# A change to a kernel

A Trainium2 kernel in Tile. Each change is traced through the code before it is run; then its result is given, and at the end why.

## The inputs

From the reference program:

~~~python
D_MODEL = 1024
BATCH = 1
SEQ = 256
DEPTH = 1
CHUNK = 64
N_META = 16
EPS = 1e-6
DN_HEADS = 8
DN_HEAD_DIM = 128
DN_QK = DN_HEADS * DN_HEAD_DIM
DN_V = DN_HEADS * DN_HEAD_DIM
CONV_WIDTH = 4
GLA_HEADS = 4
GLA_KEY_DIM = 128
GLA_VAL_DIM = 256
GLA_QK = GLA_HEADS * GLA_KEY_DIM
GLA_V = GLA_HEADS * GLA_VAL_DIM
GLA_RANK = 16
GLA_TAU = 16.0
N_GROUPS = 8
EXPERTS_PER_GROUP = 8
N_EXPERTS = N_GROUPS * EXPERTS_PER_GROUP
TOP_K = 2
D_EXPERT = 512
MOE_BLOCK = 256
IN_SPLITS = (DN_QK, DN_QK, DN_V, DN_V, DN_HEADS, DN_HEADS,
             GLA_QK, GLA_QK, GLA_V, GLA_V, GLA_RANK, D_MODEL, D_MODEL)
D_IN = sum(IN_SPLITS)
kernel_name = 'streaming_hybrid_deltanet_gla_hmoe'
_drawn_inputs = setup_inputs
def setup_inputs(seed: int = 0) -> dict:
    key = jax.random.key(seed)
    ks = jax.random.split(key, 24)
    def nrm(k, shape, scale):
        return jax.random.normal(k, shape, jnp.float32) * scale
    def gain(k, shape):
        return 1.0 + 0.05 * jax.random.normal(k, shape, jnp.float32)
    dt = jnp.exp(jax.random.uniform(ks[5], (DEPTH, DN_HEADS), jnp.float32,
                                    minval=float(np.log(1e-3)), maxval=float(np.log(1e-1))))
    return {
        'x': nrm(ks[0], (BATCH, SEQ, D_MODEL), 1.0),
        'meta_tokens': nrm(ks[1], (N_META, D_MODEL), 1.0),
        'norm_mix': gain(ks[2], (DEPTH, D_MODEL)),
        'w_in': nrm(ks[3], (DEPTH, D_MODEL, D_IN), D_MODEL ** -0.5),
        'conv_dn': nrm(ks[4], (DEPTH, CONV_WIDTH, DN_QK * 2 + DN_V), CONV_WIDTH ** -0.5),
        'a_log': jnp.log(jax.random.uniform(ks[6], (DEPTH, DN_HEADS), jnp.float32, minval=1.0, maxval=16.0)),
        'dt_bias': dt + jnp.log(-jnp.expm1(-dt)),
        'norm_head_dn': gain(ks[7], (DEPTH, DN_HEAD_DIM)),
        'w_proj_dn': nrm(ks[8], (DEPTH, DN_V, D_MODEL), DN_V ** -0.5),
        'w_alpha': nrm(ks[9], (DEPTH, GLA_RANK, GLA_QK), GLA_RANK ** -0.5),
        'b_alpha': nrm(ks[10], (DEPTH, GLA_QK), 0.1),
        'norm_head_gla': gain(ks[11], (DEPTH, GLA_VAL_DIM)),
        'w_proj_gla': nrm(ks[12], (DEPTH, GLA_V, D_MODEL), GLA_V ** -0.5),
        'w_out': nrm(ks[13], (DEPTH, D_MODEL, D_MODEL), D_MODEL ** -0.5),
        'norm_ffn': gain(ks[14], (DEPTH, D_MODEL)),
        'w_group': nrm(ks[15], (DEPTH, D_MODEL, N_GROUPS), D_MODEL ** -0.5),
        'b_group': nrm(ks[16], (DEPTH, N_GROUPS), 0.01),
        'w_router': nrm(ks[17], (DEPTH, D_MODEL, N_EXPERTS), D_MODEL ** -0.5),
        'b_router': nrm(ks[18], (DEPTH, N_EXPERTS), 0.01),
        'w1': nrm(ks[19], (DEPTH, N_EXPERTS, D_MODEL, D_EXPERT), D_MODEL ** -0.5),
        'w3': nrm(ks[20], (DEPTH, N_EXPERTS, D_MODEL, D_EXPERT), D_MODEL ** -0.5),
        'w2': nrm(ks[21], (DEPTH, N_EXPERTS, D_EXPERT, D_MODEL), D_EXPERT ** -0.5),
        'norm_final': gain(ks[22], (D_MODEL,)),
    }
def setup_inputs(seed=0):
    import zlib
    import numpy as np
    out = dict(_drawn_inputs(seed))
    spreads = {}
    factors = {'b_group': 5.026, 'b_router': 13.187, 'norm_head_gla': 2.69}
    for name, (base, spread) in spreads.items():
        noise = np.random.default_rng([zlib.crc32(name.encode()), seed]).standard_normal(out[name].shape)
        drawn = base * np.exp(spread * noise) if base else spread * noise
        out[name] = __import__('jax').numpy.asarray(drawn.astype(out[name].dtype))
    for name, factor in factors.items():
        out[name] = (out[name] * factor).astype(out[name].dtype)
    return out
~~~

## The kernel

This version passes the check below. Parts that the changes do not touch are left out, as marked.

~~~python
import math
from contextlib import ExitStack
import numpy as np
import concourse.bass as bass
import concourse.tile as tile
from concourse import mybir
from concourse.bass import ds
F32 = mybir.dt.float32
F32R = mybir.dt.float32r
BF16 = mybir.dt.bfloat16
I32 = mybir.dt.int32
AF = mybir.ActivationFunctionType
ALU = mybir.AluOpType
AX = mybir.AxisListType
PSUM = bass.MemoryType.PSUM
P = 128
D = 1024
KT = D // P
NX = 256
NM = 16
T = NX + NM
EPS = 1e-6
NEG = -30000.0
NE = 64
CAP = 32
ITEMS = 16
O_Q, O_K, O_V, O_Z, O_A, O_B = 0, 1024, 2048, 3072, 4096, 4104
# ... lines 28 to 32 left out
    def put(name, a):
        full = np.zeros((P, a.shape[1]), np.float32)
        full[:a.shape[0]] = a
        where[name] = (sum(c.shape[1] for c in cols), a.shape[1])
        cols.append(full)
# ... lines 38 to 47 left out
    put("negm", np.where((j // 32 == i // 32) & (j <= i) & (j % 32 < NM) & (i % 32 < NM), 0.0, NEG))
    put("blk8", (j // 8 == i // 8) * 1.0)
    put("mod8", (j % 8 == np.arange(8)[None, :]) * 1.0)
    put("blk8c", (j % 32 // 8 == np.arange(32)[None, :] // 8) * 1.0)
    for s in (8, 16, 32):
        put(f"lvl{s}", ((j // (2 * s) == i // (2 * s)) & (j % (2 * s) < s) & (i % (2 * s) >= s)) * 1.0)
    t = np.arange(32)[:, None]
    put("trirep", ((t <= i % 32) & (t < NM)) * 1.0)
    put("identrep", (t == i % 32) * 1.0)
    put("metaones", (t < NM) * np.ones((32, P)))
    put("metatri", ((t <= np.arange(32)[None, :]) & (t < NM)) * 1.0)
    put("diag", (j // 32 == np.arange(4)[None, :]) * 1.0)
    put("cmask", (j % 32 < NM) * 1.0)
    cuts.append(sum(c.shape[1] for c in cols))
    put("slots", np.broadcast_to(1.0 + np.arange(P) % CAP, (P, P)))
    put("wt8s", np.broadcast_to((8.0 - np.arange(8)) / 128, (P, 8)))
    put("wt8", np.broadcast_to(8.0 - np.arange(8), (P, 8)))
    put("steps", np.broadcast_to(32.0 * np.arange(1, 8), (P, 7)))
    put("icode", np.broadcast_to((np.arange(64)[:, None] * 8 + np.arange(1, 8)[None, :] + 1).reshape(1, 448), (P, 448)))
    put("ecode", np.broadcast_to(256.0 * np.arange(64), (P, 64)))
    return np.concatenate(cols, 1).astype(np.float32), where, cuts
CONSTS, CW, (CUT0, CUT1, CUT2) = const_array()
class Stop(Exception):
    pass
def build(tc, a, dbg=None, stop=None):
    nc = tc.nc
    V, S, G, PE = nc.vector, nc.scalar, nc.gpsimd, nc.tensor
    ctx = ExitStack()
    with ctx:
        _body(tc, a, dbg, stop, ctx, nc, V, S, G, PE)
def _body(tc, a, dbg, stop, ctx, nc, V, S, G, PE):
    def tap(name, ap):
        if dbg is not None and name in dbg:
            nc.sync.dma_start(dbg[name], ap)
    def stt(out, in0, scalar, in1, op0, op1, **kw):
        return V.scalar_tensor_tensor(out, in0, scalar, in1, op0=op0, op1=op1, **kw)
    def ts(out, in0, s1, s2, op0, op1=None, eng=None, **kw):
        e = eng or V
        if op1 is None:
            e.tensor_scalar(out, in0, s1, None, op0=op0, **kw)
        else:
            e.tensor_scalar(out, in0, s1, s2, op0=op0, op1=op1, **kw)
    def tt(out, in0, in1, op, eng=None):
        return (eng or V).tensor_tensor(out, in0, in1, op)
    def act(out, in_, func=AF.Copy, **kw):
        return S.activation(out, in_, func, **kw)
    def mm(out, lhsT, rhs, start=True, stop=True, **kw):
        return PE.matmul(out, lhsT, rhs, start=start, stop=stop, **kw)
    const = ctx.enter_context(tc.tile_pool(name="const", bufs=1))
    keep = ctx.enter_context(tc.tile_pool(name="keep", bufs=1))
    h = keep.tile([P, 2, D], F32, name="h")
    zero = keep.tile([P, P], BF16, name="zero")
    V.memset(zero, 0.0)
    xv = a["x"].rearrange("b (t p) d -> p (b t) d", p=P)
    late = ctx.enter_context(tc.tile_pool(name="late", bufs=1, reuse_waits="tile"))
    first = late.tile([P, 4 * D], F32, name="lateA")
    xm, xs = first[:NM, 0:D], first[:, D:4 * D].rearrange("p (i d) -> p i d", i=3)
    wsp = late.tile([P, KT, P], F32, name="lateB")
    c1 = const.tile([P, CUT1], F32, name="c1")
    nc.sync.dma_start(xm, a["meta_tokens"])
    nc.sync.dma_start(h[:, 0], xv[:, 0])
    nc.sync.dma_start(c1[:, 0:CUT0], a["consts"][:, 0:CUT0])
    nc.sync.dma_start(h[:, 1], xv[:, 1])
    ctile = [(c1, 0, CUT1)]
    def C(name, rows=P):
        o, n = CW[name]
        for t, lo, hi in ctile:
            if lo <= o < hi:
                return t[:rows, o - lo:o - lo + n]
    ident, ones = C("ident"), C("ones")
    def power(out, x, name):
        n, w = x.shape
        G.tensor_tensor(out, x, C(name, n)[:, :w], ALU.pow)
    w1v = a["w1"][0].rearrange("e (p k) f -> e p k f", p=P)
    w3v = a["w3"][0].rearrange("e (p k) f -> e p k f", p=P)
    w2v = a["w2"][0].rearrange("e (j p) d -> e p j d", p=P)
    nload, slab_dma, gathered, gather_after, lead = [0], [None], [None], [None], [None]
    def after(cell):
        return tc.issue_after(cell[0].ins) if cell[0] is not None else ExitStack()
    ring_free, ring = [], {}
    def ring_add(pool, *names):
        ring_free.extend((pool, n) for n in names)
    def ring_half(n):
        e, part, hf = n // 6, n // 2 % 3, n % 2
        if hf == 0:
            slot = ring_free.pop(0)
            ring[e, part] = (slot[0].tile([P, 4096], F32, name=slot[1], bufs=1), slot)
        t = ring[e, part][0]
        if part < 2:
            to, src = t.rearrange("p (w k f) -> p w k f", w=2, k=4)[:, hf], (w1v, w3v)[hf][e, :, 4 * part:4 * part + 4]
        elif e < NE - 1:
            to, src = t.rearrange("p (j d) -> p j d", j=4)[:, 2 * hf:2 * hf + 2], w2v[e, :, 2 * hf:2 * hf + 2]
        else:
            hs = slice(512 * hf, 512 * hf + 512)
            to, src = t.rearrange("p (j d) -> p j d", j=4)[:, :, hs], w2v[e, :, :, hs]
        with after(slab_dma):
            nc.sync.dma_start(to, src)
    def ring_more(n=6 * NE):
        while n and nload[0] < 6 * NE and (nload[0] % 2 or ring_free):
            ring_half(nload[0])
            nload[0] += 1
            n -= 1
    def ring_take(e, part):
        t, slot = ring.pop((e, part))
        ring_free.append(slot)
        return t
    mx = ExitStack()
    acts = mx.enter_context(tc.tile_pool(name="acts", bufs=1))
    lateC = late.tile([P, 4096], F32, name="lateC")
    lateD = late.tile([P, 4096], F32R, name="lateD")
    used = [0]
    def partC(n):
        used[0] += n
        assert used[0] <= 4096
        return lateC[:, used[0] - n:used[0]]
    cm = partC(CUT2 - CUT1)
    ctile.append((cm, CUT1, CUT2))
    small = acts.tile([P, 3 + 96 + 16 + 8], F32, name="small")
    nc.sync.dma_start(small, a["small"])
    convw = small[:, 3:99]
    tri = C("tri")
    wp = mx.enter_context(tc.tile_pool(name="wp", bufs=1))
    mr = ExitStack()
    xhl = mr.enter_context(tc.tile_pool(name="xhl", bufs=1, side="right"))
    wk = mr.enter_context(tc.tile_pool(name="wk", bufs=2, side="right"))
    pip = mx.enter_context(tc.tile_pool(name="pip", bufs=2, space=PSUM))
    pch = mx.enter_context(tc.tile_pool(name="pch", bufs=6, space=PSUM))
    warm = pip.tile([P, T], F32, name="ip")
    for _ in range(WARM):
        mm(warm[:, 0:P], zero, zero)
    def ps(n=0):
        return pch.tile([P, 512], F32, name=f"ch{n}", bufs=CH[n])
    def wt(shape, name, bufs=2, dt=F32):
        return wk.tile(shape, dt, name=name, bufs=bufs)
    slot_of = dict(kt="a", vr="b", dec="c", B="d", QK="e", Bs="f", Vv="g", Vt="i", x6="j", o="c", rr="f", qs="i", vt="j", vk="d",
                   mk4="a", mv4="b", mkm="c", mdd="e", mB="d", mvr="a", mvt="b", mj="y", lat="a",
                   gbs="a", gvt="b", gvm="c", gE="d", gkx="e", gkd="f", gkm="g", gS1="i", gS2="j", go="a", gj="y")
    def lane(n):
        def f(shape, name, bufs=None, dt=F32):
            if name in slot_of:
                return wk.tile(shape, dt, name=f"lane{n}{slot_of[name]}", bufs=1)
            return wk.tile(shape, dt, name=f"{name}_{n}", bufs=1)
        f.n = n
        f.ps = lambda: pch.tile([P, 512], F32, name=f"ch{n}", bufs=CH[n])
        return f
    def small_lane(n):
        def f(shape, name, bufs=None, dt=F32):
            if name in slot_of:
                i = "abcdefgijy".index(slot_of[name])
                t = glf[:, 4 + i // 2] if i < 8 else dnf[:, 6 + i // 2 % 2]
                t = t[:, i % 2 * P:i % 2 * P + P]
                return t[:, None, :] if len(shape) == 3 else t
            return wk.tile(shape, dt, name=f"{name}_{n}", bufs=1)
        f.n = n
        f.ps = lambda: pch.tile([P, 512], F32, name=f"ch{n}", bufs=CH[n])
        return f
    lanes = [lane(0), lane(1), small_lane(2)]
    slabs = []
    units = []
    def add_units(src, off, n, mov, names):
        for i in range(n):
            units.append(dict(name=names(i), slab=len(slabs), mov=mov))
            slabs.append((src, 0, KT, off + i * P, P))
    slab_tile, slab_done, s_out, ring_due = {}, [0], [1000], [0]
    def slab_load(s):
        while slab_done[0] <= s and slab_done[0] < len(slabs):
            i = slab_done[0]
            src, k0, kn, off, n = slabs[i]
            j = i % SLABS
            t = wp.tile([P, kn, n], F32, name=f"slab{j}")
            slab_dma[0] = nc.sync.dma_start(t, src.rearrange("(k p) c -> p k c", p=P)[:, k0:k0 + kn, off:off + n])
            slab_tile[i] = t
            slab_done[0] += 1
            ring_due[0] += PACE[i >= s_out[0]]
            while ring_due[0] >= 1:
                ring_more(1)
                ring_due[0] -= 1
    wsplit = {}
    def parts(key, k):
        j = key % 3
        if j == 2:
            return [wp.tile([P, k, 1024 // k], F32R, name=x) for x in ("wh", "wl")]
        return [lateD[:, o:o + 1024].rearrange("p (k c) -> p k c", k=k) for o in (2048 * j, 2048 * j + 1024)]
    def split(src_ap, n, key, eng):
        wh, wl = parts(key, KT)
        act(wh[:, :, :n], src_ap)
        tt(wl[:, :, :n], src_ap, wh[:, :, :n].bitcast(F32), ALU.subtract, eng=eng)
        wsplit[key] = (wh, wl)
    def prep(u):
        d = units[u]
        if "slab" not in d:
            split(wsp, P, u, V)
            return
        slab_load(d["slab"] + SLABS - 2)
        split(slab_tile[d["slab"]], P, u, V)
    xh = xhl.tile([P, KT, T], F32R, name="xh")
    xl = xhl.tile([P, KT, T], F32R, name="xl")
    w_in = a["w_in"][0]
    G.memset(wsp, 0.0)
    wiv = w_in.rearrange("(k p) c -> p k c", p=P)
    full = slice(0, T)
    xtok = slice(NM, T)
    def gla_units(kind, i):
        if kind == "q":
            add_units(w_in, O_GQ + i * 256, 2, xtok, lambda j: ("gq", 2 * i + j))
        elif kind == "k":
            add_units(w_in, O_GK + i * 256, 2, full, lambda j: ("gk", 2 * i + j))
        elif kind == "v":
            add_units(w_in, O_GV + i * 256, 2, full, lambda j: ("gv", i, j))
        else:
            add_units(w_in, O_R + i * 256, 2, xtok, lambda j: ("r", i, j))
    def dn_units(kind, i):
        off, mov = dict(k=(O_K, full), v=(O_V, full), q=(O_Q, slice(NM - 4, T)), z=(O_Z, xtok))[kind]
        add_units(w_in, off + i * 256, 2, mov, lambda j: (kind, 2 * i + j))
    for w in ORDER.split():
        if w == "s":
            units.append(dict(name=("s", 0), mov=full))
        elif w[0] == "g":
            gla_units(w[1], int(w[2]))
        else:
            dn_units(w[0], int(w[1]))
    add_units(w_in, O_G1, 8, xtok, lambda i: ("g1", i))
    add_units(w_in, O_G2, 8, xtok, lambda i: ("g2", i))
    add_units(a["w_proj_dn"][0], 0, 8, "dn", lambda i: ("y1", i))
    add_units(a["w_proj_gla"][0], 0, 8, "gla", lambda i: ("y2", i))
    slab_load(SLABS - 2)
    with nc.allow_non_contiguous_dma(reason="16 columns"):
        nc.sync.dma_start(wsp[:, :, 0:8], wiv[:, :, O_A:O_A + 8])
        nc.sync.dma_start(wsp[:, :, 32:40], wiv[:, :, O_B:O_B + 8])
        nc.sync.dma_start(wsp[:, :, 64:80], wiv[:, :, O_LR:O_LR + 16])
    nc.sync.dma_start(c1[:, CUT0:], a["consts"][:, CUT0:CUT1])
    nc.sync.dma_start(cm, a["consts"][:, CUT1:CUT2])
    dtb = acts.tile([P, 8], F32, name="dtb")
    nc.sync.dma_start(dtb, a["dt_bias"].to_broadcast([P, 8]))
    alb = acts.tile([P, 8], F32, name="alb")
    nc.sync.dma_start(alb, a["a_log"].to_broadcast([P, 8]))
    wal = acts.tile([P, 512], F32, name="wal")
    nc.sync.dma_start(wal[64:80], a["w_alpha"][0])
    nc.sync.dma_start(wal[80:81], a["b_alpha"])
    src = [(h[:, 0], P, NM), (h[:, 1], P, NM + P), (xm, NM, 0)]
    ssx, rsx = wt([P, 3], "ssx"), wt([P, 3], "rsx")
    V.memset(ssx, 1.0)
    act(rsx, ssx, AF.Square)
    for i in (2, 0, 1):
        x, n, col = src[i]
        ss, rs = ssx[:n, i:i + 1], rsx[:n, i:i + 1]
        if i == 0:
            stt(xs[:n, i], x, 1.0, x, ALU.mult, ALU.mult, accum_out=ss)
        else:
            act(xs[:n, i], x, AF.Square, accum_out=ss)
        ts(rs, ss, 1.0 / D, EPS, ALU.mult, ALU.add)
        power(rs, rs, "mhalf")
# ... lines 300 to 309 left out
    kqx = late.tile([P, 2, 4, 2, T], F32, name="lateA")
    dnx = late.tile([P, 8 * T + 16 * P], F32, name="lateB")
# ... lines 312 to 316 left out
    dnf = acts.tile([P, 8, NX], F32, name="dnf")
    glf = acts.tile([P, 8, NX], F32, name="glf")
    dn, gl, tg, mg = [], [], [], []
    def silu2(out, src_ap, n):
        th = wt([P, T], "th", bufs=2)
        act(th[:, :n], src_ap, AF.Tanh, scale=0.5)
        stt(out, th[:, :n], 1.0, src_ap, ALU.add, ALU.mult)
    def conv_evac(p, out, c, lo, end):
        n = end - lo
        w = convw[:, 4 * c:4 * c + 4]
        acc = wt([P, T], "acc", bufs=2)
        act(acc[:, :n], p[:, lo:end], AF.Copy, scale=w[:, 3:4])
        for back in (1, 2, 3):
            b = max(0, back - lo)
            stt(acc[:, b:n], p[:, lo + b - back:end - back], w[:, 3 - back:4 - back], acc[:, b:n], ALU.mult, ALU.add)
        silu2(out, acc[:, :n], n)
# ... lines 333 to 345 left out
            V.tensor_copy(lrT[64:80], p[64:80])
        elif kind == "v":
            hd = nm[1]
            conv_evac(p, vT[hd // 4][:, hd % 4, :], 16 + hd, 0, T)
        elif kind == "z":
            silu2(z2[nm[1]], p[:, :NX], NX)
        elif kind == "gq":
            t = gla_in["q", nm[1]] = wt([P, NX], "gq", bufs=2)
            act(t, p[:, :NX])
        elif kind == "gk":
            t = gla_in["k", nm[1]] = wt([P, T], "gk", bufs=2)
            act(t, p[:, :T])
        elif kind == "gv":
            t = gla_in["v", nm[1], nm[2]] = wt([P, T], "gv", bufs=4)
            act(t, p[:, :T])
        elif kind == "r":
            t = rT[nm[1], nm[2]] = wt([P, NX], "rT", bufs=4)
            silu2(t, p[:, :NX], NX)
        elif kind in ("g1", "g2"):
            act(tg[kind == "g2"][:, nm[1], :], p[:, :NX], AF.Tanh, scale=0.5)
        elif kind == "y1":
            stt(tg[0][:, nm[1], :], tg[0][:, nm[1], :], 1.0, p[:, :NX], ALU.add, ALU.mult)
        elif kind == "y2":
            m = tg[1][:, nm[1], :]
            stt(m, m, 1.0, p[:, :NX], ALU.add, ALU.mult)
            tt(tg[0][:, nm[1], :], tg[0][:, nm[1], :], m, ALU.add)
            act(mg[0][:, nm[1], :], tg[0][:, nm[1], :])
            tt(mg[1][:, nm[1], :], tg[0][:, nm[1], :], mg[0][:, nm[1], :].bitcast(F32), ALU.subtract)
    rtp = mo = ra = None
    def product(p, w, mv, k0, k1):
        wh, wl = w
        mh, ml = mv
        for k in range(k0, k1):
            mm(p, wh[:, k], mh(k), start=(k == 0), stop=False)
            mm(p, wh[:, k], ml(k), start=False, stop=False)
            behind[0] = mm(p, wl[:, k], mh(k), start=False, stop=(k == KT - 1))
    behind = [None]
    def moving(d):
        m = d["mov"]
        if m == "dn":
            return (lambda k: dn[0][:, k]), (lambda k: dn[1][:, k]), NX
        if m == "gla":
            return (lambda k: gl[0][:, k]), (lambda k: gl[1][:, k]), NX
        return (lambda k: xh[:, k, m]), (lambda k: xl[:, k, m]), m.stop - m.start
    def dense(u0, u1):
        for u in range(u0, u1):
            d = units[u]
            kind, hd = d["name"][:2]
            if d["name"] == ("g1", 0):
                yield [("pair", i) for i in range(4)]
                t = late.tile([P, 2, 8, NX], F32, name="lateA")
                tg.extend([t[:, 0], t[:, 1]])
                t = late.tile([P, 2, 8, NX], F32R, name="lateB")
                dn.extend([t[:, 0], t[:, 1]])
                background.append(halves(dn, dnf))
            if d["name"] == ("y1", 0):
                yield [("gla", i) for i in range(4)]
                nonlocal rtp, mo, ra
                drain_background()
                mr.close()
                rtp = ctx.enter_context(tc.tile_pool(name="rtp", bufs=1, side="right", reuse_waits="tile"))
                ra = ctx.enter_context(tc.tile_pool(name="ringa", bufs=1, side="right", reuse_waits="tile"))
                mo = ctx.enter_context(tc.tile_pool(name="mo", bufs=1, side="right", reuse_waits="tile"))
                c2 = mo.tile([P, CONSTS.shape[1] - CUT2], F32, name="c2")
                nc.sync.dma_start(c2, a["consts"][:, CUT2:])
                ctile.append((c2, CUT2, CONSTS.shape[1]))
                ring_add(ra, "ring0", "ring1")
                ring_add(late, "lateC")
                t = ra.tile([P, 2, 8, NX], F32R, name="ring2")
                gl.extend([t[:, 0], t[:, 1]])
                background.append(halves(gl, glf))
            if d["name"] == ("y2", 0):
                drain_background()
                ring_add(late, "lateB")
                for n in ("dnf", "glf"):
                    mg.append(acts.tile([P, 8, NX], F32R, name=n))
            if kind in ("gq", "gk", "gv", "r") and hd >= 2:
                yield [("gla", hd - 2)]
            if kind == "z" and hd >= 4:
                yield [("pair", (hd - 4) // 2)]
            mh, ml, n = moving(d)
            p = pip.tile([P, T], F32, name="ip")
            w = wsplit.pop(u)
            product(p[:, :n], w, (mh, ml), 0, 4)
            yield "half"
            if u + WB - 1 < len(units):
                prep(u + WB - 1)
            product(p[:, :n], w, (mh, ml), 4, 8)
            evac(d, p)
            yield d["name"]
    background = []
    def halves(out, x):
        for k in range(8):
            act(out[0][:, k], x[:, k])
            tt(out[1][:, k], x[:, k], out[0][:, k].bitcast(F32), ALU.subtract)
            yield
    def drain_background(n=None):
        while background and n != 0:
            if next(background[0], 0) == 0:
                background.pop(0)
            elif n:
                n -= 1
    abT = partC(T)
    lrT = abT
    G.memset(lrT[64:96], 1.0)
    for u in range(WB - 1):
        prep(u)
    ga = acts.tile([P, 3, 8], F32, name="ga")
    be = acts.tile([P, 3, 8], F32, name="be")
    gc = acts.tile([P, 2, 8], F32, name="gc")
    egc = acts.tile([P, 2, 8], F32, name="egc")
    negegc = acts.tile([P, 2, 8], F32, name="negegc")
    ekd = acts.tile([P, 2, 8], F32, name="ekd")
    egl = acts.tile([P, 2, 8], F32, name="egl")
    gmk = acts.tile([P, 3, 2], F32, name="gmk")
    ekm = acts.tile([P, 2], F32, name="ekm")
    la = partC(1024 + P + 24)
    def early(wt):
        ps = wt.ps
        p = ps()
        for c in range(2):
            PE.transpose(p[:, c * P:c * P + 64], abT[0:64, NM + c * P:NM + c * P + P], ident[0:64, 0:64])
        PE.transpose(p[:32, 2 * P:2 * P + 64], abT[0:64, 0:32], ident[0:64, 0:64])
        pl = []
        for c in range(3):
            q = ps()
            if c < 2:
                mm(q, lrT[64:81, NM + c * P:NM + c * P + P], wal[64:81])
            else:
                for hd in range(4):
                    mm(q[32 * hd:32 * hd + 32, 0:P], lrT[64:81, 0:32], wal[64:81, hd * P:hd * P + P])
            pl.append((q, 512 if c < 2 else P))
        pv = p[:, :3 * P].rearrange("p (c x) -> p c x", c=3)
        z = wt([P, 3, 8], "ez")
        bb = wt([P, 3, 8], "eb")
        V.memset(z[:, 2], 0.0)
        V.memset(bb[:, 2], 0.0)
        tt(z[:, 0:2], pv[:, 0:2, 0:8], dtb[:, None, :].to_broadcast([P, 2, 8]), ALU.add)
        tt(z[:32, 2], pv[:32, 2, 0:8], dtb[:32], ALU.add)
        V.tensor_copy(bb[:, 0:2], pv[:, 0:2, 32:40])
        V.tensor_copy(bb[:32, 2], pv[:32, 2, 32:40])
        az = la[:, 1024 + P:].rearrange("p (c x) -> p c x", c=3)
        act(az, z, AF.Abs)
        for c, (q, n) in enumerate(pl):
            act(la[:, c * 512:c * 512 + n], q[:, :n], AF.Abs)
        act(la, la, AF.Exp, scale=-1.0)
        ea = wt([P, 8], "ea")
        act(ea, alb, AF.Exp)
        act(be, bb, AF.Exp, scale=-1.0)
        act(la, la, AF.Ln, bias=1.0)
        stt(az, z, 0.0, az, ALU.max, ALU.add)
        stt(ga, az, -1.0, ea[:, None, :].to_broadcast([P, 3, 8]), ALU.mult, ALU.mult)
        ts(be, be, 1.0, None, ALU.add)
        V.reciprocal(be, be)
        for c, (q, n) in enumerate(pl):
            v = la[:, c * 512:c * 512 + n]
            stt(v, q[:, :n], 0.0, v, ALU.min, ALU.subtract)
        yield EW
        p = ps()
        gx = ga[:, 0:2, :].rearrange("p c x -> p (c x)")
        with tc.issue_after(behind[0].ins):
            mm(p[:, 0:16], tri, gx)
            mm(p[:, 16:32], ones, gx)
            mm(p[:, 32:40], C("trirep", 32), ga[:32, 2])
            mm(p[:, 40:48], C("metaones", 32), ga[:32, 2])
            mm(p[:, 48:56], C("identrep", 32), be[:32, 2])
        gcf, glf = gc.rearrange("p c x -> p (c x)"), wt([P, 16], "glf")
        V.tensor_copy(gcf, p[:, 0:16])
        V.tensor_copy(glf, p[:, 16:32])
        act(egc.rearrange("p c x -> p (c x)"), gcf, AF.Exp)
        act(egl.rearrange("p c x -> p (c x)"), glf, AF.Exp)
        tt(glf, glf, gcf, ALU.subtract)
        act(ekd.rearrange("p c x -> p (c x)"), glf, AF.Exp)
        ts(negegc, egc, -1.0, None, ALU.mult)
        mk = wt([P, 6, 4], "mk")
        tt(mk, p[:, 32:56].rearrange("p (a b) -> p a b", b=4), C("diag")[:, None, :].to_broadcast([P, 6, 4]), ALU.mult)
        V.tensor_reduce(gmk.rearrange("p a b -> p (a b)"), mk, axis=AX.X, op=ALU.add)
        tt(ekm, gmk[:, 1], gmk[:, 0], ALU.subtract)
        act(ekm, ekm, AF.Exp)
        ts(ekm, ekm, C("cmask"), None, ALU.mult)
        tap("gc", gc)
        tap("be", be)
        tap("la", la)
        yield 1
    blk8, blk8c, mod8, diag = C("blk8"), C("blk8c"), C("mod8"), C("diag")
    X32 = [partC(128).rearrange("p (n x) -> p n x", n=4) for i in range(2)]
    for x in X32:
        G.memset(x, 0.0)
    def inverse(B, n, top, wt):
        ps = wt.ps
        W = n * P
        def fl(t):
            return t.rearrange("p n x -> p (n x)")
        def masked(name, eng=G):
            t = wt([P, n, P], "Bs")
            tt(t, B, C(name)[:, None, :].to_broadcast([P, n, P]), ALU.mult, eng=eng)
            return t
        def narrow(name):
            return wt([P, n, 32], name)
        def block_product(x, y):
            p = ps()
            for m in range(n):
                for b in range(0, P, 32):
                    mm(p[b:b + 32, 32 * m:32 * m + 32], x[:, m, b:b + 32], y[:, m])
            return p[:, :32 * n]
        def widen(out, x, k):
            tt(out.rearrange("p n (b i) -> p n b i", i=32), x[:, :, None, :].to_broadcast([P, n, k, 32]),
               diag[:, None, :k, None].to_broadcast([P, n, k, 32]), ALU.mult)
        Vv = wt([P, n, P], "Vv")
        W, Vc, X = narrow("W"), narrow("Vc"), narrow("Xc")
        b8 = masked("blk8", BLK and G or V)
        bc, ex = wt([P, n, 8], "bc"), wt([P, n, 8, 8], "ex")
        V.tensor_reduce(bc, b8.rearrange("p n (b i) -> p n i b", i=8), axis=AX.X, op=ALU.add)
        tt(ex, bc[:, :, None, :].to_broadcast([P, n, 8, 8]), mod8[:, None, :, None].to_broadcast([P, n, 8, 8]), ALU.mult)
        yield 2
        p = ps()
        mm(p[:, :n * 64], blk8, ex.rearrange("p n k i -> p (n k i)"))
        lp = ex.rearrange("p n k i -> p (n k i)")
        act(lp, p[:, :n * 64])
        vc, tm = wt([P, n, 8], "vc"), wt([P, n, 8], "tm")
        G.tensor_copy(vc, mod8[:, None, :].to_broadcast([P, n, 8]))
        for k in range(7):
            tt(tm[:, :, k + 1:], ex[:, :, k, k + 1:], vc[:, :, k:k + 1].to_broadcast([P, n, 7 - k]), ALU.mult, eng=G)
            tt(vc[:, :, k + 1:], vc[:, :, k + 1:], tm[:, :, k + 1:], ALU.subtract, eng=G)
        tt(Vc.rearrange("p n (b i) -> p n b i", i=8), vc[:, :, None, :].to_broadcast([P, n, 4, 8]),
           blk8c.rearrange("p (b i) -> p b i", i=8)[:, None].to_broadcast([P, n, 4, 8]), ALU.mult)
        V.transpose(fl(W), fl(Vc))
        widen(Vv, Vc, 4)
        bs = masked("lvl8")
        yield 2
        for s in (8, 16):
            act(fl(X), block_product(bs, W))
            if top > s:
                bs = masked(f"lvl{2 * s}")
            yield 1
            tt(fl(W), fl(W), block_product(Vv, X), ALU.subtract)
            V.transpose(fl(Vc), fl(W))
            widen(Vv, Vc, 4)
            yield 1
            if top == s:
                inverse.out = Vv
                return
        x3, x6, Vt = X32[wt.n], wt([P, n, 64], "x6"), wt([P, n, 64], "Vt")
        G.memset(x6[0:64], 0.0)
        widen(Vt, W, 2)
        px = ps()
        for m in range(n):
            for b in (32, 96):
                mm(px[b:b + 32, 32 * m:32 * m + 32], bs[:, m, b:b + 32], W[:, m])
        for b in (32, 96):
            act(x3[b:b + 32], px[b:b + 32, 0:32 * n].rearrange("p (n x) -> p n x", n=n))
# ... lines 597 to 617 left out
    def meta(b, wt):
        ps = wt.ps
# ... lines 620 to 645 left out
        B = wt([P, 1, P], "mB")
# ... lines 647 to 661 left out
    def pair(hp, wt):
        ps = wt.ps
        h0 = 2 * hp
        b, i0 = h0 // 4, h0 % 4
        def K(hh, c):
            return kq[b][:, i0 + hh, 0, NM + c * P:NM + c * P + P]
        def Q(hh, c):
            return kq[b][:, i0 + hh, 1, NM + c * P:NM + c * P + P]
        def KQ(hh, c):
            return kq[b][:, i0 + hh, :, NM + c * P:NM + c * P + P]
        def VV(hh, c):
            return vT[b][:, i0 + hh, NM + c * P:NM + c * P + P]
        order = [(hh, c) for hh in range(2) for c in range(2)]
        def col(t, m):
            hh, c = order[m]
            return t[:, c, h0 + hh:h0 + hh + 1]
        def hc(t):
            return t[:, :, h0:h0 + 2].rearrange("p c x -> p x c")
# ... lines 680 to 722 left out
        B, QK = wt([P, 4, P], "B"), wt([P, 4, P], "QK")
# ... lines 724 to 785 left out
    half = acts.tile([P, 3], F32, name="half")
# ... lines 787 to 793 left out
    triu = acts.tile([P, P], I32, name="triu")
    V.tensor_copy(triu, tri)
    def gla(hd, wt):
        ps = wt.ps
# ... lines 798 to 820 left out
        E = wt([P, 1040], "gE")
# ... lines 822 to 888 left out
    nfp = const.tile([P, KT], F32, name="nfp")
    sob = const.tile([P, 2 * P], BF16, name="sob")
    V.tensor_copy(sob, c1[:, CUT0:])
    wr = acts.tile([P, KT, 72], F32, name="wr")
# ... lines 893 to 895 left out
    brt = const.tile([P, 72], F32, name="brt")
# ... lines 897 to 899 left out
    def router():
        for k in range(KT):
            ts(wr[:, k], wr[:, k], small[:, 99 + k:100 + k], None, ALU.mult)
            yield
    background.append(router())
    emitted = set()
    waiting = [(early, (), {("s", 0)}, ("early",))]
# ... lines 907 to 916 left out
    def step_chains():
        for i in range(3):
            if running[i] is None:
                for j, (f, args, needs, name) in enumerate(waiting):
                    if needs <= emitted and (name[0] == "meta") == (i == 2):
                        running[i] = [f(*args, lanes[i]), 0, name]
                        del waiting[j]
                        break
# ... lines 925 to 932 left out
    def drain(*names):
        while not set(names) <= emitted:
            tick[0] += 1
            step_chains()
# ... lines 937 to 952 left out
    hph = rtp.tile([P, 2, KT, P], F32R, name="hph")
    hpl = rtp.tile([P, 2, KT, P], F32R, name="hpl")
    ssp = rtp.tile([P, 2, 4], F32, name="ssp")
    lgp, hT = [ps(1), ps(1)], {}
    def logits(s):
        for k in range(2):
            for t in range(2):
                behind[0] = mm(lgp[t][:, 0:72], hT[s][:, k, t * P:t * P + P], wr[:, 2 * s + k], start=(s == 0 and k == 0), stop=(s == 3 and k == 1))
    for s in range(4):
        p = [pip.tile([P, T], F32, name="ip") for _ in range(2)]
# ... lines 963 to 977 left out
        for t in range(2):
# ... lines 979 to 982 left out
            junk = rtp.tile([P, 256], F32, name="junk")
# ... lines 984 to 987 left out
        hT[s] = rtp.tile([P, 2, NX], F32, name="hT", bufs=2)
# ... lines 989 to 996 left out
    rst = const.tile([P, 2], F32, name="rst")
# ... lines 998 to 1000 left out
    lg = const.tile([P, 2, 72], F32, name="lg")
    for t in range(2):
        stt(lg[:, t], lgp[t][:, 0:72], rst[:, t:t + 1], brt, ALU.mult, ALU.add)
    mx.close()
    ring_add(late, "lateD")
    tap("h", h)
    if stop == "mixer":
        return
    w2p = ctx.enter_context(tc.tile_pool(name="w2p", bufs=2, reuse_waits="tile"))
    pm = ctx.enter_context(tc.tile_pool(name="pm", bufs=1, space=PSUM, reuse_waits="tile"))
    C2 = C
    def rt(shape, name):
        return mo.tile(shape, F32, name=name)
    def rmax(out, x):
        V.tensor_reduce(out, x, axis=AX.X, op=ALU.max)
    b8, b88 = [P, 2, 8], [P, 8, 8]
    wt8, wt8s = C2("wt8"), C2("wt8s")
    def over_e(x):
        return x[:, :, None].to_broadcast(b88)
    def over_g(x):
        return x[:, None, :].to_broadcast(b88)
    def grid(x):
        return x.rearrange("p (g e) -> p g e", g=8)
# ... lines 1024 to 1036 left out
    oh12 = mo.tile([P, 2, 2, 64], BF16, name="oh12")
# ... lines 1038 to 1051 left out
    prk = pm.tile([P, 512], F32, name="misc")
    cold = pm.tile([P, 512], F32, name="h13")
# ... lines 1054 to 1056 left out
    def count(o, parts):
        parts = [(w, t, i) for w, t in parts for i in range(2)]
        for n, (w, t, i) in enumerate(parts):
            behind[0] = mm(o, w, oh12[:, t, i], start=(n == 0), stop=(n == len(parts) - 1))
# ... lines 1061 to 1089 left out
    cd1, cd2, niti = rt([P, 2], "cd1"), rt([P, 2], "cd2"), mo.tile([P, 1], I32, name="niti")
    items, itemi = rt([P, ITEMS], "items"), mo.tile([P, ITEMS], I32, name="itemi")
# ... lines 1092 to 1111 left out
    ring_add(ctx.enter_context(tc.tile_pool(name="ringb", bufs=1, reuse_waits="tile")), *(f"ring{i}" for i in range(3, 3 + RINGB)))
    ring_more()
    def bank(*names):
        return [pm.tile([P, 512], F32, name=n) for n in names]
    slots = C("slots")
    XG, WOT, SC = {}, {}, {}
    def gather(xg, ohs, n, kn=None, banks=("misc",)):
        kn = kn or min(KT, 512 // n)
        for i, k0 in enumerate(range(0, KT, kn)):
            p = pm.tile([P, 512], F32, name=banks[i % len(banks)])
# ... lines 1122 to 1130 left out
    def group(g):
        es = slice(GR * g, GR * g + GR)
        ohs = w2p.tile([P, 2, GR * CAP], F32R, name="ohs")
        orep = w2p.tile([P, 2, GR, P], F32, name="orep", bufs=1)
# ... lines 1135 to 1138 left out
        XG[g] = w2p.tile([P, KT, GR * CAP], F32, name="xg")
# ... lines 1140 to 1143 left out
        p = pm.tile([P, 512], F32, name="misc")
# ... lines 1145 to 1147 left out
        SC[g] = w2p.tile([P, GR, 2], F32, name="sc")
        V.tensor_copy(SC[g], p[:, 0:2 * GR].rearrange("p (e c) -> p e c", c=2))
        yield
        for e0 in range(0, GR, 2):
            p = pm.tile([P, 512], F32, name="misc")
# ... lines 1153 to 1155 left out
            WOT[g, e0] = w2p.tile([P, 2, 2, P], F32, name="wot", bufs=4)
            act(WOT[g, e0], p.rearrange("p (e t x) -> p e t x", e=2, t=2))
            yield
    def up(xg, pieces, cols, ph, between=None):
        for k in range(KT):
            if between and k == 4:
                between()
            w = pieces[k // 4].rearrange("p (w k f) -> p w k f", w=2, k=4)
            for j in range(4):
                lead[0] = mm(ph[32 * j:32 * j + 32, 0:256], xg[:, k, cols], w[:, :, k % 4, j * P:j * P + P],
                   start=(k == 0), stop=(k == KT - 1))
        return ph
    late_dve = [None]
    def swiglu(ph, sc):
        sl = w2p.tile([P, P], F32, name="sl")
        act(sl, ph[:, 0:P], AF.Silu, scale=sc[:, 0:1])
        hid = w2p.tile([P, P], F32, name="hid")
        late_dve[0] = V.scalar_tensor_tensor(hid, ph[:, P:256], sc[:, 0:1], sl, op0=ALU.mult, op1=ALU.mult)
        return hid
    def turn(hid):
        p = pm.tile([P, 512], F32, name="misc")
        PE.transpose(p[:, 0:P], hid, ident)
        hT = w2p.tile([P, P], F32, name="hT")
        V.tensor_copy(hT, p[:, 0:P])
        return hT
    def down_mm(py, hT, w, j):
        for hf in range(2):
            mm(py[hf][32 * j:32 * j + 32], hT[:, 32 * j:32 * j + 32], w[:, hf * 512:hf * 512 + 512])
    def scaled(py, sc):
        ys = w2p.tile([P, 1024], F32, name="ys")
        act(ys[:, 0:512], py[0], AF.Copy, scale=sc[:, 1:2])
        ts(ys[:, 512:1024], py[1], sc[:, 1:2], None, ALU.mult)
        return ys
    def down(hT, w2t, sc):
        py = bank("y0", "y1")
        w = w2t.rearrange("p (j d) -> p j d", j=4)
        for j in range(4):
            down_mm(py, hT, w[:, j], j)
        return scaled(py, sc)
    def back(out, wot, ys, start, stop):
        for t in range(2):
            for hf in range(2):
                mm(out[2 * t + hf], wot[:, t], ys[:, hf * 512:hf * 512 + 512], start=start, stop=stop)
    def overflow():
        n_over = nc.values_load(niti[0:1, 0:1], min_val=0, max_val=ITEMS - 1)
        with tc.If(n_over > 0):
            with tc.For_i(0, n_over) as it:
                ex = nc.values_load(itemi[0:1, ds(it, 1)], engines=(mybir.EngineType.SP,), min_val=0, max_val=NE - 1)
                dd = w2p.tile([P, 2, 2], F32, name="dd", bufs=1)
# ... lines 1205 to 1207 left out
                o1_, o2_ = (w2p.tile([P, 2, P], F32, name=n, bufs=1) for n in ("ov1", "ov2"))
                gt = w2p.tile([P, 2, 2], F32, name="ogt", bufs=1)
                ohs = w2p.tile([P, 2, GR * CAP], F32R, name="ohs")
                p, q = pm.tile([P, 512], F32, name="misc"), pm.tile([P, 512], F32, name="h13")
# ... lines 1212 to 1217 left out
                q = pm.tile([P, 512], F32, name="h13")
# ... lines 1219 to 1223 left out
                    V.tensor_copy(ohs[:, t, 0:CAP], o1_[:, t, 0:CAP])
                    PE.transpose(p[:, t * P:t * P + P], o1_[:, t], ident)
                wot = w2p.tile([P, 2, 2, P], F32, name="wot", bufs=4)
                V.tensor_copy(wot[:, 0], p[:, 0:256].rearrange("p (t x) -> p t x", t=2))
                xg = w2p.tile([P, KT, GR * CAP], F32, name="xg")
                for _ in gather(xg[:, :, 0:CAP], ohs[:, :, 0:CAP], CAP):
                    pass
                ph = pm.tile([P, 512], F32, name="h13")
                for k in range(KT):
                    wo = w2p.tile([P, 1024], F32, name="ys")
                    for w, src in enumerate((w1v, w3v)):
                        nc.sync.dma_start(wo[:, 512 * w:512 * w + 512], src[ds(ex, 1), :, k].rearrange("o p f -> (o p) f"))
                    for j in range(4):
                        lead[0] = mm(ph[32 * j:32 * j + 32, 0:256], xg[:, k, 0:CAP], wo.rearrange("p (w f) -> p w f", w=2)[:, :, j * P:j * P + P],
                           start=(k == 0), stop=(k == KT - 1))
                hT = turn(swiglu(ph, gt[:, 0]))
                py = bank("y0", "y1")
                for j in range(4):
                    wo = w2p.tile([P, 1024], F32, name="ys")
                    nc.sync.dma_start(wo, w2v[ds(ex, 1), :, j].rearrange("o p d -> (o p) d"))
                    down_mm(py, hT, wo, j)
                ys = scaled(py, gt[:, 0])
                for t in range(2):
                    py = bank("y0", "y1")
                    for hf in range(2):
                        hs = slice(512 * hf, 512 * hf + 512)
                        mm(py[hf], wot[:, 0, t], ys[:, hs])
                        tt(h[:, t, hs], h[:, t, hs], py[hf], ALU.add)
    nxt = group(0)
    next(nxt)
    next(nxt)
    def first_group():
        gather_after[0] = lead[0]
        next(nxt)
        next(nxt)
        gather_after[0] = None
        with after(gathered):
            gates()
        for _ in nxt:
            pass
    def keep_warm():
        dummy = pm.tile([P, 512], F32, name="misc")
        with after(lead):
            for _ in range(WARM4):
                mm(dummy[:, 0:P], zero, zero)
    last = None
    for e in range(NE):
        g, i = divmod(e, GR)
        if i == 0 and e:
            for _ in nxt:
                pass
            nxt = group(g + 1) if g + 1 < NE // GR else iter(())
        a0, a1 = ring_take(e, 0), ring_take(e, 1)
        with after(lead if e == 1 else [None]):
            ph = up(XG[g], (a0, a1), slice(CAP * i, CAP * i + CAP), bank("acc3" if e == 1 else "h13")[0],
                    {0: first_group, NE - 1: keep_warm}.get(e))
        hid = swiglu(ph, SC[g][:, i])
        if e == 0:
            nxt = group(1)
        if e == 1:
            acc = bank("acc0", "acc1", "acc2", "acc3")
        if last is not None:
            back(acc, *last, start=(e == 1), stop=False)
        hT = turn(hid)
        for _ in range(2):
            next(nxt, None)
        c0 = ring_take(e, 2)
        if e == NE - 1:
            break
        ys = down(hT, c0, SC[g][:, i])
        last = (WOT[g, i // 2 * 2][:, i % 2], ys)
        if e == 1:
            with tc.issue_after(late_dve[0].ins):
                overflow_list()
        if e == OVER:
            back(acc, *last, start=False, stop=False)
            last = None
            slab_dma[0] = None
            overflow()
            gathered[0] = None
        ring_more()
        if e == NE - 2:
            for t in range(2):
                for hf in range(2):
                    mm(acc[2 * t + hf], ident, h[:, t, hf * 512:hf * 512 + 512], start=False, stop=False)
            nfin = keep.tile([P, 2, D], F32, name="h")[:, 0]
            nc.sync.dma_start(nfin, a["norm_final"][None, :].to_broadcast([P, D]))
    py, sc, wot = bank("y0", "misc", "y1", "h13"), SC[g][:, i], WOT[g, i // 2 * 2][:, i % 2]
    ys = w2p.tile([P, 1024], F32, name="ys")
    w = c0.rearrange("p (j d) -> p j d", j=4)
    ss = [w2p.tile([P, 2], F32, name="fss") for _ in range(2)]
    o = [w2p.tile([P, D], F32, name="xg") for _ in range(2)]
    def home(t, hf):
        with after(lead):
            lead[0] = mm(acc[2 * t + hf], wot[:, t], ys[:, 512 * hf:512 * hf + 512], start=False, stop=True)
        act(o[t][:, 512 * hf:512 * hf + 512], acc[2 * t + hf], AF.Square, scale=D ** -0.5, accum_out=ss[t][:, hf:hf + 1])
    for hf in range(2):
        with after(lead):
            for q in range(2 * hf, 2 * hf + 2):
                for j in range(4):
                    lead[0] = mm(py[q][32 * j:32 * j + 32, 0:256], hT[:, 32 * j:32 * j + 32], w[:, j, 256 * q:256 * q + 256])
        q = 2 * hf
        act(ys[:, 256 * q:256 * q + 256], py[q][:, 0:256], AF.Copy, scale=sc[:, 1:2])
        ts(ys[:, 256 * q + 256:256 * q + 512], py[q + 1][:, 0:256], sc[:, 1:2], None, ALU.mult)
        if hf == 0:
            home(0, 0)
    for t, hf in ((1, 0), (0, 1), (1, 1)):
        home(t, hf)
    rs = []
    for t in range(2):
        rs.append(w2p.tile([P, 1], F32, name="rss"))
        with after(late_dve) if t else ExitStack():
            late_dve[0] = stt(rs[t], ss[t][:, 0:1], EPS, ss[t][:, 1:2], ALU.add, ALU.add)
        power(rs[t], rs[t], "mhalf")
        if t == 0:
            late_dve[0] = stt(o[0][:, 0:512], acc[0], rs[0], nfin[:, 0:512], ALU.mult, ALU.mult)
            nc.sync.dma_start(a["out"][0:P, 0:512], o[0][:, 0:512])
    for t, hf in ((0, 1), (1, 0), (1, 1)):
        hs = slice(512 * hf, 512 * hf + 512)
        with after(late_dve):
            stt(o[t][:, hs], acc[2 * t + hf], rs[t], nfin[:, hs], ALU.mult, ALU.mult)
        (nc.sync, S)[hf].dma_start(a["out"][t * P:t * P + P, hs], o[t][:, hs])
GR = 4
OVER = 7
WARM = 60
WARM2 = 80
WARM3 = 12
WARM4 = 50
SLABS = 5
BLK = 1
CH = (3, 2, 1)
EW = 5
TICKS = 1
WB = 3
PACE = (0.5, 0.75)
RINGB = 1
ORDER = "gq0 gk0 gv0 s gr0 k0 k1 v0 v1 q0 q1 k2 z0 k3 gv1 v2 z1 v3 gr1 q2 z2 q3 z3 gq1 gk1 gv2 gr2 gv3 gr3"
CHAINS = "m0 p0 g0 p1 g1 m1 p2 p3 g2 g3"
def layout(i):
    f = np.float32
    small = np.concatenate([
        i["norm_head_dn"][0].reshape(1, P).T, i["norm_head_gla"][0].reshape(2, P).T,
        i["conv_dn"][0].reshape(4, 24, P).transpose(2, 1, 0).reshape(P, 96),
        i["norm_ffn"][0].reshape(KT, P).T, i["norm_ffn"][0].reshape(P, KT),
        i["norm_mix"][0].reshape(KT, P).T], 1)
    out = {k: np.ascontiguousarray(v) for k, v in i.items() if k not in ("norm_head_dn", "norm_head_gla", "conv_dn", "norm_ffn", "norm_mix")}
    out["small"] = np.ascontiguousarray(small)
    out["consts"] = CONSTS
    return out
_SHAPE = (1, NX, D)
def kernel(**inputs):
    import concourse.bacc as bacc
    from concourse.bass_utils import run_bass_kernel_spmd
    arrays = layout({k: np.asarray(v) for k, v in inputs.items()})
    nc = bacc.Bacc("TRN2", target_bir_lowering=False, num_devices=1)
    a = {k: nc.dram_tensor(k, v.shape, mybir.dt.from_np(v.dtype), kind="ExternalInput").ap() for k, v in arrays.items()}
    a["out"] = nc.dram_tensor("out", (NX, D), F32, kind="ExternalOutput").ap()
    with tile.TileContext(nc) as tc:
        build(tc, a)
    r = run_bass_kernel_spmd(nc, [arrays], core_ids=[0])
    return r.results[0]["out"].reshape(_SHAPE)
~~~

## The check

Each version is built for the chip and then run in the instruction-level simulator with its race detector on. The run must end, and the outputs must be finite and agree with the reference within bounds. A version can fail by a data race, a semaphore race, a deadlock, NaN or inf, wrong values, a read of memory that it has not written, or a refusal by the build. The simulator fills memory that was never written with NaN and refuses most reads of bytes that still belong to an earlier tile. Tile gives a tile its slot at its first write; tiles of one tag take their slots in the order in which the code first writes them, while other ready work may be reordered; a deadlock over slots is found when the kernel is built.

## Change 1, to the kernel above

~~~diff
--- before.py
+++ after.py
@@ -1351,7 +1351,7 @@
 WARM4 = 50
 SLABS = 5
 BLK = 1
-CH = (3, 2, 1)
+CH = (2, 2, 1)
 EW = 5
 TICKS = 1
 WB = 3
~~~

### Trace

1. The diff has one hunk. `CH = (3, 2, 1)` becomes `CH = (2, 2, 1)`. `CH[n]` is used in `ps(n)` and in `f.ps` of `lane` and `small_lane`, always as `bufs=CH[n]` for a `[P, 512]` F32 tile of tag `ch{n}` in the PSUM pool `pch`. Only tag `ch0` changes, from three slots to two. No operand, shape, index or semaphore is altered in the text.

2. Space. A `[P, 512]` F32 tile is 2048 bytes per partition, one bank. The mixer has `pip` with tag `ip` at two banks, and `ch0`, `ch1`, `ch2` at 3+2+1 = 6, eight in total, which is what PSUM has. The new total is 2+2+2+1 = 7. The build cannot refuse for space.

3. Question: does any user of lane 0 hold more than two `ch0` tiles at once? The printed users are `early` and `inverse`; `meta`, `pair` and `gla` are partly left out and are not judged. `early` is first in `waiting`, with name `("early",)`, so the filter `(name[0] == "meta") == (i == 2)` sends it to lane 0 or lane 1. The loop `for i in range(3)` tries lane 0 first. Part of `waiting` is left out, so lane 1 has to be considered as well; its count is 2 both before and after.

4. Allocations in `early`, by hand. `p = ps()` is first written by `PE.transpose(p[:, c * P:c * P + 64], ...)`. Then `for c in range(3): q = ps()` gives q0, q1 and q2, each first written by its `mm`. Up to `yield EW`, that makes four tiles of one tag, first written in the order p, q0, q1, q2.

5. Last readers. The readers of p are the `tt(z...)` additions and the `V.tensor_copy(bb...)` copies; they need `dtb`, the memsets and p only. Every q is read twice: by `act(la[:, c * 512:c * 512 + n], q[:, :n], AF.Abs)`, and later by `stt(v, q[:, :n], 0.0, v, ALU.min, ALU.subtract)`. Between those come `act(la, la, AF.Exp, scale=-1.0)` and `act(la, la, AF.Ln, bias=1.0)`, both over all of `la`, that is columns 0 to 1175. The piece for q2 is columns 1024 to 1151, inside that range.

6. With three slots: p, q0 and q1 take them. q2 needs a slot, and p is released once its readers have run, none of which depends on q2. Then q0, q1 and q2 fill the three slots, all Abs run, Exp and Ln run, and the three `stt` release them. The old value is exactly enough.

7. With two slots: p and q0 take both. q1 waits for p, whose readers do not need q1, so q1 gets that slot. Now q0 and q1 hold both slots and q2 waits for either one to be released.

8. Can q0 or q1 be released without q2? Releasing q0 needs its `stt`, which reads `v = la[:, 0:512]` after Ln. Ln follows Exp over the whole of `la`, and Exp follows the Abs write of columns 1024 to 1151, which reads q2. q2 is written only by the four `mm(q[32 * hd:32 * hd + 32, 0:P], ...)`, which need the slot. For q1 the chain is the same through `la[:, 512:1024]`. The circle is q2's slot → `stt` of q0 or q1 → Ln → Exp → Abs of q2 → q2.

9. Does reordering open it? These are true data dependencies through `la`, so no priority order helps. Without `offset=`, tags share slots only with themselves, so the freed eighth bank does not serve `ch0`. `yield EW` comes after the `stt` loop, so no interleaving point divides this section. If `early` ran on lane 1, two slots would close the same circle even before the change; since the earlier version passes, `early` runs on lane 0.

10. Other places. `lgp` uses `ps(1)`, which is unchanged. In the printed lines of `inverse`, each `p` or block product is consumed by the next instruction, so two slots suffice there. The left-out chain lines cannot undo the circle in `early`.

11. Weighing: the slot circle is certain on every schedule and appears when slots are assigned during the build, before any value could be wrong. Nothing else printed competes with it. The forecast is a deadlock over `ch0`, with q2 of `early` waiting for q0 or q1.

Verdict before the run: it deadlocks (chance of passing: 2 in 100).

### Result

The version deadlocked.

~~~text
DeadlockException: Deadlock detected!
Tile vc_2_2501 (needed by I-2503, InstTensorCopy from kernel.py::566) is waiting for a slot of tag 'vc_2' (without tag= or offset=, a tile's tag is its name) of pool 'wk' (bufs=1); all of that tag's slots are held by vc_2_1210.
Tile vc_1_2842 (needed by I-2844, InstTensorCopy from kernel.py::566) is waiting for a slot of tag 'vc_1' (without tag= or offset=, a tile's tag is its name) of pool 'wk' (bufs=1); all of that tag's slots are held by vc_1_1607.
Tile vc_0_3194 (needed by I-3196, InstTensorCopy from kernel.py::566) is waiting for a slot of tag 'vc_0' (without tag= or offset=, a tile's tag is its name) of pool 'wk' (bufs=1); all of that tag's slots are held by vc_0_1431.
Tile h_11118 (needed by I-11119, InstDMACopy from kernel.py::1310) is waiting for a slot of tag 'h' (without tag= or offset=, a tile's tag is its name) of pool 'keep' (bufs=1); all of that tag's slots are held by h_61.
Tile ch0_519 (needed by I-520, InstMatmult from kernel.py::95) is waiting for a slot of tag 'ch0' (without tag= or offset=, a tile's tag is its name) of pool 'pch' (bufs=2); all of that tag's slots are held by ch0_515, ch0_517.
Tile slab3_3098 (needed by I-3099, InstDMACopy from kernel.py::218) is waiting for a slot of tag 'slab3' (without tag= or offset=, a tile's tag is its name) of pool 'wp' (bufs=1); all of that tag's slots are held by slab3_2696.
Tile slab4_3171 (needed by I-3172, InstDMACopy from kernel.py::218) is waiting for a slot of tag 'slab4' (without tag= or offset=, a tile's tag is its name) of pool 'wp' (bufs=1); all of that tag's slots are held by slab4_2766.
Tile wh_2879 (needed by I-2881, InstActivation from kernel.py::93) is waiting for a slot of tag 'wh' (without tag= or offset=, a tile's tag is its name) of pool 'wp' (bufs=1); all of that tag's slots are held by wh_2698.
[cut]
~~~

## Trying a fix

Step 8 found this circle: `ch0_519` is q2 of `early`, first written by a matmul, and `ch0_515` and `ch0_517`, q0 and q1, hold both slots. The other printed waits likely only queue behind it; the message is cut.

~~~diff
--- before.py
+++ after.py
@@ -469,5 +469,5 @@
         pl = []
         for c in range(3):
-            q = ps()
+            q = ps() if c < 2 else lanes[2].ps()
             if c < 2:
                 mm(q, lrT[64:81, NM + c * P:NM + c * P + P], wal[64:81])
~~~

q2 now takes the single `ch2` slot, so `ch0` carries only p, q0 and q1, with q1 taking the slot of p. The total stays at seven banks. Lane 2 runs only `meta`, which likely starts after `early` has passed its `stt` loop, so `ch2` should be free. The remaining risk is a left-out chain on lane 0 that holds three tiles; lane 1 likely runs the same chains with two. Chance of passing: 86 in 100.

The patched version passed the check.

The pass confirms that q2 in `ch2` opens the circle, and that two `ch0` slots suffice for the left-out chain lines too; the patched version was not run on a chip. The patch cures the fault and keeps `CH = (2, 2, 1)`. It gives up lane 2's only slot until the `stt` of q2. That `meta` starts later, and which chains lane 1 runs, were guesses at left-out lines.

## Why change 1 failed

Tile hands a slot on only after the last use of the tile that holds it, and `act(la, la, AF.Exp, scale=-1.0)` and the `AF.Ln` step stand between the first and last reads of q0, q1 and q2. All three therefore need slots together. Before the change, the third `ch0` slot protected these lines.

On a chip. The build stops while the instructions are being ordered, so no program exists and nothing reaches a chip.

The trace in hindsight. Step 8 decided it, and its circle holds; the counts of steps 2 and 5 recount correctly. Steps 3 and 9 had to infer the lane, since parts of `waiting` and `step_chains` are left out; the message agrees by naming `ch0`. It also agrees with step 7 that the slot of p is handed on, since the holders are two later tiles with a third waiting. The trace left the demands of `pair` and `gla` on `ch0` unjudged; the patched version keeps `CH = (2, 2, 1)` and passes, so two slots suffice for whatever runs on lane 0.

To carry over. When a tag's slot count is lowered, count the tiles of that tag which are live together. Where an instruction depends on the first reads of several tiles, and the last reads of those tiles depend on it, all of those tiles must hold slots at once.
